# A change to a kernel

A Trainium2 kernel in raw Bass. Each change is traced through the code before it is run; then its result is given, and at the end why.

## The inputs

From the reference program:

~~~python
D_MODEL = 2048
BATCH = 1
SEQ = 512
DEPTH = 2
N_MIXERS = 2
BLOCK = 128
NEG_INF = -1e30
RMS_EPS = 1e-6
FOX_HEAD_DIM = 64
FOX_HEADS = D_MODEL // FOX_HEAD_DIM
FOX_WIDTH = FOX_HEADS * FOX_HEAD_DIM
FOX_IN = 4 * FOX_WIDTH + FOX_HEADS
SWA_HEAD_DIM = 64
SWA_Q_HEADS = D_MODEL // SWA_HEAD_DIM
SWA_KV_HEADS = SWA_Q_HEADS // 8
SWA_GROUP = SWA_Q_HEADS // SWA_KV_HEADS
SWA_WINDOW = 128
SWA_WIDTH = SWA_Q_HEADS * SWA_HEAD_DIM
SWA_KV_WIDTH = SWA_KV_HEADS * SWA_HEAD_DIM
SWA_IN = 2 * SWA_WIDTH + 2 * SWA_KV_WIDTH
ROPE_THETA = 500000.0
ROT_DIM = SWA_HEAD_DIM // 4
N_FOX_LAYERS = (DEPTH + 1) // 2
N_SWA_LAYERS = DEPTH // 2
DEPTH_2 = 1
CHUNK = 64
D_RWKV = D_MODEL // 2
D_HGRN = D_MODEL - D_RWKV
RWKV_HEAD = 64
RWKV_HEADS = D_RWKV // RWKV_HEAD
DECAY_RANK = max(32, int(round(1.8 * D_RWKV ** 0.5 / 32)) * 32)
A_RANK = max(32, int(round(1.8 * D_RWKV ** 0.5 / 32)) * 32)
VRES_RANK = max(32, int(round(1.3 * D_RWKV ** 0.5 / 32)) * 32)
HGRN_EXPAND = 128
def setup_inputs(seed=0):
    out = dict(first_inputs(seed))
    for name, value in second_inputs(seed + 1).items():
        if name != "x":
            out[name + "_2"] = value
    return out
def setup_inputs(seed=0):
    import zlib
    import numpy as np
    out = dict(_drawn_inputs(seed))
    spreads = {}
    factors = {'norm_g': 6.604,
     'swa_sinks': 34.329,
     'final_g': 2.683,
     'w_decay_up_2': 8.0,
     'a0_2': 7.577,
     'a_up_2': 2.82,
     'k_k_2': 45.332,
     'k_a_2': 6.186,
     'ln_x_w_2': 20.57,
     'ln_x_b_2': 47.664,
     'g_norm_w_2': 15.595,
     'ln_b_2': 2.809}
    for name, (base, spread) in spreads.items():
        noise = np.random.default_rng([zlib.crc32(name.encode()), seed]).standard_normal(out[name].shape)
        drawn = base * np.exp(spread * noise) if base else spread * noise
        out[name] = __import__('jax').numpy.asarray(drawn.astype(out[name].dtype))
    for name, factor in factors.items():
        out[name] = (out[name] * factor).astype(out[name].dtype)
    return out
~~~

## The kernel

This version passes the check below. Parts that the changes do not touch are left out, as marked.

~~~python
from contextlib import ExitStack
import numpy as np
import concourse.bass as bass
from concourse import mybir
F32 = mybir.dt.float32
F32R = mybir.dt.float32r
BF16 = mybir.dt.bfloat16
U8 = mybir.dt.uint8
ALU = mybir.AluOpType
ACT = mybir.ActivationFunctionType
AX_X = mybir.AxisListType.X
P = 128
D = 2048
SEQ = 512
TT = SEQ // P
KT = D // P
N = 512
HD = 64
GROUPS = D // N
GH = N // HD
HEADS = D // HD
PAIRS = HEADS // 2
# ... lines 23 to 31 left out
ROT = 8
# ... lines 33 to 42 left out
FOX0, OUT0 = 0, PAIRS
# ... lines 44 to 56 left out
WORDS = 54848
# ... lines 58 to 61 left out
def build(nc, a, out):
    with ExitStack() as ctx:
        def sb(name, shape, dt=F32):
            return ctx.enter_context(nc.sbuf_tensor(name, shape, dt))
        def sem(name):
            return ctx.enter_context(nc.semaphore(name))
# ... lines 68 to 73 left out
        mc, mc_split = twin("mc", WORDS - 32768)
        banks = [ctx.enter_context(nc.psum_tensor(f"bank{b}", [P, N], F32)) for b in range(8)]
# ... lines 76 to 84 left out
        class Carve:
            def __init__(self, region, at_=0):
                self.region, self.at = region, at_
            def __call__(self, *shape, dt=F32):
                n = int(np.prod(shape))
                words = n if dt == F32 else (n * 2 + 3) // 4
                v = self.region[:, self.at:self.at + words]
                self.at += words
                assert self.at <= self.region.shape[1], self.at
                if dt != F32:
                    v = v.bitcast(dt)
                names = "abcd"[:len(shape)]
                if len(shape) > 1:
                    v = v.rearrange(f"p ({' '.join(names)}) -> p {' '.join(names)}",
                                    **{x: s for x, s in zip(names, shape)})
                return v
# ... lines 101 to 110 left out
        eps = {e: small[:, 12 + k:13 + k] for k, e in enumerate((RMS_EPS, LN_EPS, GN_EPS, HGRN_EPS))}
        def programs():
            h_hi, h_lo = [ma_split[:, x:x + 8192].rearrange("p (k s) -> p k s", k=KT) for x in (0, 8192)]
            y_hi, y_lo = [mb_split[:, x:x + 8192].rearrange("p (k s) -> p k s", k=KT) for x in (0, 8192)]
            x_chan = mb[:, 0:8192].rearrange("p (k s) -> p k s", k=KT)
# ... lines 116 to 125 stand in the diff
            pt_at = fx.at
# ... lines 127 to 135 stand in the diff
            scratch.at = pt_at
            f0, f1, f2, f3 = [scratch(SEQ) for _ in range(4)]
            sx = Carve(area, SEQ)
            kvtok, kzs, qtok = sx(TT, N), sx(SEQ), sx(TT, N)
            sx.at += SEQ
            o_raw = qtok.rearrange("p t n -> p (t n)").rearrange("p (c s) -> p c s", c=4)
            sprob, sprobt, sgs = sx(2, 2, 2 * P), sx(2, 2, 2 * P), sx(2, SEQ)
            assert sx.at <= 8704
            rope_at = sx.at - 4 * SEQ
            kdup = sgs[:, 0, :].rearrange("p (t n) -> p t n", t=TT)
            diag = sgs[:, 1, :].rearrange("p (t n) -> p t n", t=TT)
            sx.at = 8704
# ... lines 148 to 155 left out
            junk = prob[:, 0, :]
# ... lines 157 to 159 left out
            bank_free = [sem(f"bank_free{j}") for j in range(4)]
# ... lines 161 to 163 left out
            gains_in = sem("gains_in")
            par_in, rope_in, zeroed, wfg_ready, f_done = (sem("params_in"), sem("rope_in"), sem("zeroed"), sem("w_f_scaled"),
                                                          sem("f_done"))
# ... lines 167 to 172 stand in the diff
            res_in = [sem("res_in0"), sem("res_in1")]
            x1_turned, x1_sq, x1_stored = sem("x1_turned"), sem("x1_squared"), sem("x1_stored")
            ss_ready, rstd_ready, diag_ready = sem("row_squares"), sem("rstd_ready"), sem("diag_ready")
# ... lines 176 to 181 left out
            S_BANK, T_BANK, O_BANK = (banks[4], banks[5]), banks[6], banks[7]
# ... lines 183 to 192 left out
            def products(pe, b, lhs_w, act_hi, act_lo, needs, slot0=None, tiles=range(4)):
                for kt in range(KT):
# ... lines 195 to 200 left out
                    for j in tiles:
                        c = slice(j * P, (j + 1) * P)
                        if kt == 0 and b:
                            pe.wait_ge(bank_free[j], freed(b, j))
                        if lhs_w:
                            mm = pe.matmul(banks[j][:], wh[:, c], act_hi[:, kt, :], start=(kt == 0), stop=False)
                            pe.matmul(banks[j][:], wl[:, c], act_hi[:, kt, :], start=False, stop=False)
                            last = pe.matmul(banks[j][:], wh[:, c], act_lo[:, kt, :], start=False, stop=(kt == KT - 1))
                        else:
                            mm = pe.matmul(banks[j][:], act_hi[:, kt, c], wh, start=(kt == 0), stop=False)
                            pe.matmul(banks[j][:], act_hi[:, kt, c], wl, start=False, stop=False)
                            last = pe.matmul(banks[j][:], act_lo[:, kt, c], wh, start=False, stop=(kt == KT - 1))
# ... lines 213 to 216 left out
                        yield 4 * kt + j
            def fox_scores(pe, c, k):
                n, e, b = 8 * c + k, k // TT, k % TT
# ... lines 220 to 231 stand in the diff
                pe.wait_ge(p_norm, n + 1)
                if n:
                    pe.wait_ge(t_out, n)
                for kb in range(k % TT + 1):
# ... lines 236 to 242 stand in the diff
                    pe.wait_ge(f_abs, 1)
                for t in range(TT):
                    mm = pe.transpose(O_BANK[:, t * P:(t + 1) * P], v_raw[:, t * P:(t + 1) * P], ident[:])
                mm.then_inc(v_turned, 1)
            def fox_values(pe, c):
                pe.wait_ge(t_out, 8 * c + 8)
                pe.wait_ge(v_out, c + 1)
                for kb in range(TT):
                    for e in range(2):
                        hs = slice(e * HD, (e + 1) * HD)
                        mm = pe.matmul(O_BANK[hs, kb * P:SEQ], vt[:, kb, hs], probts[e][:, kb, kb * P:SEQ],
# ... lines 254 to 261 stand in the diff
                                fox_v(pe, c)
                            if k == 9:
                                fox_values(pe, c)
                            if k < 8:
                                fox_scores(pe, c, k)
                            if 1 <= k <= 8:
                                fox_turn(pe, c, k - 1)
            def x_block(b):
                return (0, b - OUT0 - 1) if OUT0 < b <= KV else (1, b - OUT1 - 1) if OUT1 < b <= RW0 else None
            def x_turn_side(pe, b, s):
                layer, n = x_block(b)
                first = KT * layer
                if s < 2:
                    for cc in (2 * s, 2 * s + 1):
                        for t in range(TT):
                            pe.wait_ge(bank_free[t], b)
# ... lines 278 to 287 left out
            def x_turn_act(act, b, s):
# ... lines 289 to 298 left out
                elif s == 2:
                    for t in range(TT):
                        if layer + n + t:
                            act.wait_ge(x1_sq, first + 4 * n + t)
                        act.activation(junk, xb[n % 2][:, t, :], ACT.Square, accum_out=ssq[:, t, n:n + 1]).then_inc(x1_sq, 1)
                if n == 3 and s == 3:
                    act.wait_ge(ss_ready, layer + 1)
                    act.activation(root4, ss4, ACT.Sqrt, bias=eps[RMS_EPS], scale=1.0 / D).then_inc(rb_root, 1)
                if n == 3 and s == 5:
                    act.wait_ge(ss_done, layer + 2)
                    act.activation(rb, banks[4][:], ACT.Copy).then_inc(rb_ready, 1)
# ... lines 310 to 354 left out
            def swa_scores(pe, g, k):
# ... lines 356 to 362 left out
                for b in (k % TT, k % TT + 1):
# ... lines 364 to 366 left out
                    for e in range(2):
                        hs = slice(e * HD, (e + 1) * HD)
                        pe.matmul(to(b, e), qt[hs, p, b * P:(b + 1) * P], kzs[hs, k0:k1], start=False, stop=True
                                  ).then_inc(s_done, 1)
            def swa_turn(pe, g, k):
# ... lines 372 to 381 left out
                mm.then_inc(t_done, 1)
            def swa_values(pe, g, k):
                n, p, b = UNITS0 + 16 * g + k, k // TT, k % TT
                pe.wait_ge(t_out, n + 1)
                if b == 0:
                    pe.wait_ge(o_out, PAIRS + 4 * g + p)
# ... lines 388 to 401 left out
            def first_pe(pe):
                for b in range(RW0):
                    if b == 1:
                        pe.wait_ge(consts_in, CONSTS)
                    def needs(kt):
# ... lines 407 to 412 left out
                        if b in (OUT0, OUT1):
                            pe.wait_ge(y_hi_ready, KT * (b == OUT1) + kt + 1)
                            pe.wait_ge(y_lo_ready, KT * (b == OUT1) + kt + 1)
                    outp = OUT0 <= b < KV or b >= OUT1
                    by_channel = b < OUT0 or SWA0 <= b < OUT1 and (b - SWA0) % 2 == 1
                    g = (b - SWA0) // 2
                    for point in products(pe, b, by_channel, y_hi if outp else h_hi, y_lo if outp else h_lo, needs):
                        s = point // 8
                        if SWA0 <= b <= OUT1:
# ... lines 422 to 431 stand in the diff
                            swa_turn_pe(pe, g, s)
                    if b == 0:
                        pe.wait_ge(zeroed, 2)
# ... lines 435 to 437 left out
                        for kt in range(KT):
                            mm = pe.matmul(O_BANK[0:HEADS, :], w_f[:, kt, :], x_chan[:, kt, :], start=(kt == 0),
                                           stop=(kt == KT - 1))
                        mm.then_inc(f_done, 1)
            def split_act(act, s):
                if s < TOTAL_SLOTS:
# ... lines 444 to 446 left out
                    act.activation(w_high[:, s % NH, :, :], w_raw[:, s % NR, :, :], ACT.Copy).then_inc(w_hi, 1)
            def fox_step_act(act, c, k):
                n = 8 * c + k
                if k < 8:
                    nk = (k % TT + 1) * P
                    act.wait_ge(max_ready, n + 1)
                    if n >= 2:
                        act.wait_ge(t_done, n - 1)
                    act.activation(prob[:, n % 2, 0:nk], S_BANK[n % 2][:, 0:nk], ACT.Exp, bias=nmax[:, k:k + 1],
                                   accum_out=rsum[:, k:k + 1]).then_inc(p_exp, 1)
                if k == 3:
                    act.wait_ge(v_turned, c + 1)
                    act.activation(vt.rearrange("p t n -> p (t n)"), O_BANK[:], ACT.Copy).then_inc(v_out, 1)
                if 1 <= k <= 8 and k % 2:
                    fox_turn_out(act, c, k - 1)
# ... lines 462 to 467 stand in the diff
                to = probts[k // TT][:, 0:b + 1, b * P:(b + 1) * P]
                frm = T_BANK[:, 0:(b + 1) * P].rearrange("p (k q) -> p k q", q=P)
                (eng.tensor_copy(to, frm) if eng is nc.vector else eng.activation(to, frm, ACT.Copy)).then_inc(t_out, 1)
            def swa_step_act(act, g, k):
                n, p, b = UNITS0 + 16 * g + k, k // TT, k % TT
                if k < 16:
                    nk = count(b)
                    i = 2 * (n % 4)
                    act.wait_ge(max_ready, n + 2 - n % 2)
                    act.wait_ge(t_done, n - 1)
# ... lines 478 to 485 left out
                if k >= 5 and k % 4 == 1:
                    p = (k - 5) // 4
                    act.wait_ge(pv_done, HEADS + 16 * g + 4 * p + 4)
                    act.activation(o_raw[:, p, :], O_BANK[:], ACT.Copy).then_inc(o_out, 1)
            def swa_turn_out(eng, g, k):
                n, b = UNITS0 + 16 * g + k, k % TT
                nk = count(b)
                eng.wait_ge(t_done, n + 1)
                if n - UNITS0 >= 2:
                    eng.wait_ge(pv_done, HEADS + n - UNITS0 - 1)
                to, frm = sprobt[:, n % 2, :, 0:nk], two(T_BANK[:], nk)
                (eng.tensor_copy(to, frm) if eng is nc.vector else eng.activation(to, frm, ACT.Copy)).then_inc(t_out, 1)
            def swa_y_act(act, g, p):
                act.wait_ge(wy, 4 * g + p + 1)
                act.activation(y_hi[:, 4 * g + p, :], sgate[:, p, :], ACT.Copy).then_inc(y_hi_ready, 1)
# ... lines 501 to 504 left out
            def swa_turned_act(act, g):
                if g == 0:
                    act.wait_ge(x1_stored, 16 * GROUPS)
                for ct in (0, 2):
                    act.wait_ge(q_turned, 4 * g + ct + 1)
                    act.activation(qt[:, ct, :], S_BANK[0][:], ACT.Copy).then_inc(q_out[0], 1)
                act.wait_ge(k_turned, g + 1)
                act.activation(kzs[0:HD, :], T_BANK[0:HD, :], ACT.Copy).then_inc(k_out[0], 1)
            def first_act(act):
                act.wait_ge(zeroed, 1)
# ... lines 515 to 517 left out
                for b in range(RW0):
                    g = (b - SWA0) // 2
                    for s in range(BLOCK_SLOTS):
                        if b == 0:
                            for kt in ((0, 1, 2, 3) if s == 0 else (2 * s + 2, 2 * s + 3) if s < 7 else ()):
# ... lines 523 to 525 left out
                                    act.wait_ge(x_in[kt // 2], 16)
                                act.activation(h_hi[:, kt, :], x_chan[:, kt, :], ACT.Copy,
                                               scale=gains_t[:, 0, kt:kt + 1]).then_inc(h_hi_ready, 1)
                                if kt >= 3:
# ... lines 530 to 535 stand in the diff
                                if 0 <= c < PAIRS:
# ... lines 537 to 549 stand in the diff
                            if (b - SWA0) % 2 == 1 and b < OUT1:
                                if s == 1:
                                    swa_turned_act(act, g)
                                for k in swa_steps(g, s):
                                    swa_step_act(act, g, k)
                            elif g >= 1:
                                if s == 0:
                                    for p in range(4):
                                        act.wait_ge(bank_free[p], b)
# ... lines 559 to 565 left out
                    if b == 0:
                        act.wait_ge(consts_in, CONSTS)
                        act.wait_ge(ss_done, 1)
                        act.activation(rb, T_BANK[:], ACT.Sqrt, bias=eps[RMS_EPS], scale=1.0 / D).then_inc(rb_root, 1)
                    if b == KV:
                        act.wait_ge(rstd_ready, 1)
                        for t in range(TT):
                            act.wait_ge(gemm_done, 4 * b + t + 1)
                            act.activation(kvtok[:, t, :], banks[t][:], ACT.Copy, scale=rstd4[:, t:t + 1]
                                           ).then_inc(bank_free[t], 1)
                    if SWA0 <= b < OUT1 and (b - SWA0) % 2 == 0:
# ... lines 577 to 579 left out
                        for t in (0, 2):
                            act.wait_ge(gemm_done, 4 * b + t + 1)
                            act.activation(qtok[:, t, :], banks[t][:], ACT.Copy, scale=rstd8[:, t:t + 1]
                                           ).then_inc(bank_free[t], 1)
            def split_dve(dve, s):
                if s < TOTAL_SLOTS:
                    dve.wait_ge(w_hi, s + 1)
                    dve.tensor_tensor(w_low[:, s % NR, :, :], w_raw[:, s % NR, :, :], w_high[:, s % NH, :, :].bitcast(F32),
                                      ALU.subtract).then_inc(w_lo, 1)
            def fox_step_dve(dve, st, c, k):
                n = 8 * c + k
                if k < 8:
                    nk = (k % TT + 1) * P
                    dve.wait_ge(s_done, n + 1)
# ... lines 594 to 602 left out
                if k == 9:
                    dve.wait_ge(pv_done, 2 * c + 2)
                    dve.wait_ge(gate_ready, c + 1)
                    dve.tensor_tensor(gate2[:, c % 2, :], O_BANK[:], gate2[:, c % 2, :], ALU.mult).then_inc(o_out, 1)
                    dve.wait_ge(y_hi_ready, c + 1)
                    dve.tensor_tensor(y_lo[:, c, :], gate2[:, c % 2, :], y_hi[:, c, :].bitcast(F32), ALU.subtract
                                      ).then_inc(y_lo_ready, 1)
            def fox_take(dve, st, c):
                if c == 0:
                    dve.wait_ge(rb_root, 1)
                    dve.reciprocal(rb, rb).then_inc(rb_ready, 1)
# ... lines 614 to 632 stand in the diff
            def forget_dve(dve, st):
                h = slice(0, HEADS)
                dve.wait_ge(f_done, 1)
                dve.tensor_tensor(f0[h, :], O_BANK[h, :], rb[h, :], ALU.mult).then_inc(f_abs, 1)
                dve.wait_ge(f_abs, 1)
                st(dve.tensor_scalar(f0[h, :], f0[h, :], b_f[h, :], None, ALU.add))
                st(dve.tensor_scalar(f1[h, :], f0[h, :], -1.0, None, ALU.mult))
                dve.tensor_tensor(f1[h, :], f1[h, :], f0[h, :], ALU.max).then_inc(f_abs, 1)
                st(dve.tensor_scalar(f2[h, :], f0[h, :], 0.0, None, ALU.min))
# ... lines 642 to 648 stand in the diff
                sn = sin_.unsqueeze(2).broadcast_to([P, TT, heads, ROT])
                v = [r[:, 0:TT * heads * ROT].rearrange("p (t h r) -> p t h r", t=TT, h=heads) for r in ropes]
                st(dve.tensor_tensor(v[0], x1, cs, ALU.mult))
# ... lines 652 to 654 left out
                st(dve.tensor_tensor(x1, v[0], v[1], ALU.subtract))
                return dve.tensor_tensor(x2, v[2], v[3], ALU.add)
            def swa_max(dve, st, g, k):
                n, p, b = UNITS0 + 16 * g + k, k // TT, k % TT
                i = slice(2 * (n % 4), 2 * (n % 4) + 2)
                h = slice(GH * g + 2 * p, GH * g + 2 * p + 2)
                for e in range(2):
                    dve.wait_ge(s_done, UNITS0 + 2 * (n - n % 2 - UNITS0) + 4)
# ... lines 663 to 667 left out
                dve.tensor_tensor(esink[:, i], nmax2[:, i], sinkb[:, h], ALU.add).then_inc(sink_in, 1)
            def swa_step_dve(dve, st, g, k):
                n, p, b = UNITS0 + 16 * g + k, k // TT, k % TT
                i = slice(2 * (n % 4), 2 * (n % 4) + 2)
                if k < 16:
                    nk = count(b)
# ... lines 674 to 678 left out
                if k < 16:
# ... lines 680 to 683 left out
                    dve.tensor_tensor(sprob[:, n % 2, :, 0:nk], sprob[:, n % 2, :, 0:nk],
                                      rden[:, i].unsqueeze(2).broadcast_to([P, 2, nk]), ALU.mult).then_inc(p_norm, 1)
            def swa_turned_dve(dve, g):
# ... lines 687 to 692 left out
                dve.tensor_copy(kzs[HD:P, :], T_BANK[HD:P, :]).then_inc(k_out[1], 1)
            def swa_y_dve(dve, g, p):
                dve.wait_ge(o_out, PAIRS + 4 * g + p + 1)
                dve.wait_ge(wgate, 4 * g + p + 1)
                dve.tensor_tensor(sgate[:, p, :], sgate[:, p, :], o_raw[:, p, :], ALU.mult).then_inc(wy, 1)
                dve.wait_ge(y_hi_ready, KT + 4 * g + p + 1)
                dve.tensor_tensor(y_lo[:, 4 * g + p, :], sgate[:, p, :], y_hi[:, 4 * g + p, :].bitcast(F32), ALU.subtract
# ... lines 700 to 709 stand in the diff
                    g = (b - SWA0) // 2
                    for s in range(BLOCK_SLOTS):
                        if b == 0:
                            for kt in ((0, 1, 2, 3) if s == 0 else (2 * s + 2, 2 * s + 3) if s < 7 else ()):
# ... lines 714 to 716 left out
                                dve.scalar_tensor_tensor(h_lo[:, kt, :], x_chan[:, kt, :], gains_t[:, 0, kt:kt + 1],
                                                         h_hi[:, kt, :].bitcast(F32), ALU.mult, ALU.subtract
                                                         ).then_inc(h_lo_ready, 1)
                                if kt:
                                    dve.wait_ge(sq_ready, kt + 1)
# ... lines 722 to 727 stand in the diff
                            dve.tensor_tensor(w_f, w_f, gains_t[:, 0, :].unsqueeze(2).broadcast_to([P, KT, HEADS]), ALU.mult
                                              ).then_inc(wfg_ready, 1)
                            st(dve.tensor_scalar(nsinkb, sinkb, -1.0, None, ALU.mult))
                        if b == 1 and s == 0:
                            dve.wait_ge(consts_in, CONSTS)
                        if b <= OUT0 + 1:
                            for c in (b - 2, b - 1):
                                if 0 <= c < PAIRS:
# ... lines 736 to 743 left out
                        if SWA0 <= b <= OUT1:
                            if b == SWA0 and s == 0:
                                dve.wait_ge(rope_in, 32)
                                for t in range(TT):
                                    dve.wait_ge(bank_free[t], KV + 1)
# ... lines 749 to 766 left out
                        if s == BLOCK_SLOTS - 1:
                            if b < OUT0:
                                fox_take(dve, st, b)
                            elif OUT0 <= b < KV or b >= OUT1:
                                n = b - (OUT0 if b < KV else OUT1)
                                dve.wait_ge(res_in[n % 2], 16 * (n // 2 + 1 + 2 * (b >= OUT1)))
                                for t in range(TT):
                                    dve.wait_ge(gemm_done, 4 * b + t + 1)
                                    to = xb[n % 2][:, t, :]
                                    dve.tensor_tensor(to, banks[t][:], to, ALU.add).then_inc(bank_free[t], 1)
                            elif b >= SWA0 and (b - SWA0) % 2 == 0:
                                for t in (1, 3):
                                    dve.wait_ge(gemm_done, 4 * b + t + 1)
                                    dve.tensor_scalar(qtok[:, t, :], banks[t][:], rstd8[:, t:t + 1], None, ALU.mult
                                                      ).then_inc(bank_free[t], 1)
                                for t in (0, 2):
                                    dve.wait_ge(bank_free[t], b + 1)
                                for t in (1, 3):
                                    dve.wait_ge(bank_free[t], b + 1)
# ... lines 786 to 791 left out
                            elif b >= SWA0:
                                dve.wait_ge(rb_ready, 2)
                                for p in range(4):
                                    dve.wait_ge(gemm_done, 4 * b + p + 1)
                                    dve.tensor_tensor(sgate[:, p, :], banks[p][:], rb, ALU.mult).then_inc(bank_free[p], 1)
            def first_sp(sp):
# ... lines 798 to 801 left out
                for to, frm in ((ident[:], "ident"), (identb[:], "identb"), (maskb[:], "maskb"), (small[:, 12:16], "eps"),
                                (tril4[:], "tril4"), (lmaskt[:], "lmaskt")):
                    sp.dma_start(to, a[frm]).then_inc(consts_in, 16)
# ... lines 805 to 809 left out
            def first_pool(pool):
                pool.dma_start(gains_t[:], a["gains_t"]).then_inc(gains_in, 16)
                pool.wait_ge(x_in[2], 16)
                pool.dma_start(w_f, a["w_f"]).then_inc(par_in, 16)
                pool.dma_start(b_f[0:HEADS, :], a["b_f"]).then_inc(par_in, 16)
                pool.dma_start(sinkb, a["sinks"].broadcast_to([P, HEADS])).then_inc(par_in, 16)
# ... lines 816 to 828 stand in the diff
                    for t in range(TT):
                        pool.wait_ge(bank_free[t], OUT0 + n + 1)
                    pool.dma_start(x1_rows[:, :, n * N:(n + 1) * N], xb[n % 2]).then_inc(x1_stored, 16)
                    if n < 2:
# ... lines 833 to 835 left out
                        pool.dma_start(xb[n], x_rows[:, :, (n + 2) * N:(n + 3) * N]).then_inc(res_in[n], 16)
                pool.wait_ge(x1_stored, 16 * GROUPS)
                pool.wait_ge(y_lo_ready, 2 * KT)
                for n in range(2):
                    pool.dma_start(xb[n], x1_rows[:, :, n * N:(n + 1) * N]).then_inc(res_in[n], 16)
                second_params(pool)
                for n in range(GROUPS):
                    for t in range(TT):
                        pool.wait_ge(bank_free[t], OUT1 + n + 1)
                    pool.dma_start(x2_rows[:, :, n * N:(n + 1) * N], xb[n % 2]).then_inc(x1_stored, 16)
                    if n < 2:
# ... lines 847 to 849 left out
                        pool.dma_start(xb[n], x1_rows[:, :, (n + 2) * N:(n + 3) * N]).then_inc(res_in[n], 16)
# ... lines 851 to 873 left out
            raw = mb[:, t_at:t_at + 4 * (SEQ + 1)].rearrange("p (j s) -> p j s", j=4)
# ... lines 875 to 920 left out
            PART_B, CHUNKS = 8, 12
# ... lines 922 to 951 left out
            D_BANK = banks[7]
# ... lines 953 to 977 left out
            C_BANK = {name: banks[b] for name, b, _ in CHUNK if b}
# ... lines 979 to 1029 left out
            def chunk_pe(pe, u, i):
                if i < 4:
# ... lines 1032 to 1039 left out
                    for half, x in enumerate((bt, kt_)):
                        for h in range(2):
                            hs = slice(h * HD, (h + 1) * HD)
# ... lines 1043 to 1071 left out
                elif i % 3 == 1:
# ... lines 1073 to 1075 left out
                    for h in range(2):
                        hs = slice(h * HD, (h + 1) * HD)
                        mm = pe.matmul(C_BANK[f"U{c}"][:, hs], xt[:, 2 * c + h, :], r0s[:, hs], start=True, stop=True)
                    mm.then_inc(c_pe, 1)
                elif i % 3 == 2:
# ... lines 1081 to 1086 left out
                    bank = C_BANK[f"O{c}"]
                    if c:
                        pe.matmul(bank[:, 0:P], ar[:, c, 1, :], stbd, start=True, stop=False)
                    for h in range(2):
                        hs = slice(h * HD, (h + 1) * HD)
# ... lines 1092 to 1095 left out
                    if c < NCH - 1:
                        bank = C_BANK[f"S{c}"]
# ... lines 1098 to 1103 left out
            def chunk_r(pe, u, c):
                if c == 0:
                    c_wait(pe, "act", u - 1, f"R{NCH - 1}")
                bank = C_BANK[f"R{c}"]
                if c:
                    pe.matmul(bank[:, 0:P], ar[:, c, 0, :], stbd, start=True, stop=False)
                for h in range(2):
                    hs = slice(h * HD, (h + 1) * HD)
# ... lines 1112 to 1114 left out
            def hg_pe(pe, h, m):
# ... lines 1116 to 1120 left out
                if 8 <= m < 16:
# ... lines 1122 to 1125 left out
                    to, frm = four(D_BANK[:]), four(rhs)
                    if lv < LEVELS:
                        to, frm = halves(to, lv)[1], halves(frm, lv)[1]
# ... lines 1129 to 1190 left out
            def rw_act(act, st, u, k):
# ... lines 1192 to 1218 left out
                if k in (PART_B + 2, PART_B + 3):
                    to, frm = ((bt, kk), (kt_, ksh))[k - PART_B - 2]
# ... lines 1221 to 1236 left out
            def chunk_act(act, u, i):
                if 4 <= i < 13 and (i - 4) % 3 < 2:
                    lv, part = FIRST_LEVEL + (i - 4) // 3, (i - 4) % 3
                    for p in range(2):
                        name = f"{'XW'[part]}{lv}{p}"
                        c_wait(act, "pe", u, name)
                        to, frm = xw[:, 4 * p:4 * p + 4, :], four(C_BANK[name][:])
                        if part:
                            to, frm = halves(to, lv)[0], halves(frm, lv)[0]
# ... lines 1246 to 1380 left out
            def rw_dve(dve, st, u, k):
# ... lines 1382 to 1432 left out
                f3 = ft.rearrange("p (x d) -> p x d", d=HD)
# ... lines 1434 to 1508 left out
            def hg_dve(dve, st, h, m):
# ... lines 1510 to 1540 left out
                if 8 <= m < 16:
                    d_wait(dve, "hg", h, m)
                    lv, to, frm = m - 8, att, four(D_BANK[:])
                    if lv < LEVELS:
                        to, frm = halves(to, lv)[1], halves(frm, lv)[1]
# ... lines 1546 to 1699 left out
            def second_pool(pool):
# ... lines 1701 to 1724 left out
                for n in range(GROUPS):
                    if n >= 2:
                        for t in range(TT):
                            pool.wait_ge(bank_free[t], freed(OUT2 + n - 1, t))
                    pool.dma_start(xr[n % 2], x2_rows[:, :, n * N:(n + 1) * N]).then_inc(x2_in[n % 2], 16)
                    pool.dma_start(gb[n % 2], a["final_g"][:, n * N:(n + 1) * N].broadcast_to([P, N])).then_inc(x2_in[n % 2], 16)
                    if n == 1:
                        c_wait(pool, "act", UNITS - 1, f"O{NCH - 1}")
                        pool.dma_start(ln_w, a["ln"][0:1, :].broadcast_to([P, D])).then_inc(ln_in, 16)
                        pool.dma_start(ln_b, a["ln"][1:2, :].broadcast_to([P, D])).then_inc(ln_in, 16)
            def norm_pool(pool):
                pool.wait_ge(ln_in, 32)
                for t in range(TT - 1):
                    for half in range(2):
                        c = slice(half * D // 2, (half + 1) * D // 2)
                        pool.wait_ge(ln_times, 2 * t + half + 1)
                        pool.tensor_tensor(x3[:, t, c], x3[:, t, c], ln_b[:, c], ALU.add).then_inc(ln_ready, 1)
# ... lines 1742 to 1777 left out
def kernel(**inputs):
# ... lines 1779 to 1782 left out
    fw, sw, w2 = x["fox_w_in"][0], x["swa_w_in"][0], x["w_in_2"][0]
    lo, hi = 4 * RW, 4 * RW + 2 * RANK
    def blocks(w):
# ... lines 1786 to 1792 stand in the diff
        blocks(sw[:, D:D + 2 * GROUPS * HD]), blocks(np.concatenate(swa, axis=2).reshape(D, -1)),
        blocks(x["swa_w_out"][0])])
    rw = blocks(np.concatenate([w2[:, j * RW:(j + 1) * RW].reshape(D, UNITS, 1, P) for j in range(4)], axis=2).reshape(D, -1))
    hg = blocks(np.concatenate([w2[:, hi + j * RW:hi + (j + 1) * RW].reshape(D, UNITS, 1, P) for j in range(4)], axis=2
                               ).reshape(D, -1))
    rw, hg = [v.reshape(UNITS, BLOCK_SLOTS, P, 2 * N) for v in (rw, hg)]
    wa = w2[:, lo:hi].reshape(2, 8, P, P).transpose(0, 2, 1, 3).reshape(2, P, 2 * N)
# ... lines 1800 to 1802 left out
    parts += [hg[UNITS - 2], hg[UNITS - 1], blocks(x["w_out_2"][0].reshape(KT, P, D)[Y_ORDER].reshape(D, D))]
# ... lines 1804 to 1854 left out
~~~

## The check

Each version is built for the chip and then run in the instruction-level simulator with its race detector on. The run must end, and the outputs must be finite and agree with the reference within bounds. A version can fail by a data race, a semaphore race, a deadlock, NaN or inf, wrong values, a read of memory that it has not written, or a refusal by the build. The simulator fills memory that was never written with NaN and refuses most reads of bytes that still belong to an earlier tile.

## Change 1, to the kernel above

~~~diff
--- before.py
+++ after.py
@@ -116,10 +116,17 @@
             HI_AT, AREA_AT = NR * 1024, (NR + NH) * 1024
             w_raw, w_low = [m[:, 0:HI_AT].rearrange("p (s k n) -> p s k n", s=NR, k=2) for m in (mc, mc_split)]
             w_high = mc_split[:, HI_AT:AREA_AT].rearrange("p (s k n) -> p s k n", s=NH, k=2)
-            area = mc[:, AREA_AT:WORDS - 32768]
+            area, area_split = [m[:, AREA_AT:WORDS - 32768] for m in (mc, mc_split)]
             fx = Carve(area)
             rb = fx(SEQ)
-            f_c, qz, kz, vt, gate2 = fx(SEQ), fx(2, SEQ), fx(2, SEQ), fx(TT, P), fx(2, SEQ)
+            f_c = area_split[:, fx.at:fx.at + SEQ]
+            fx.at += SEQ
+            q_ones, k_sums = [area_split[:, fx.at + 2 * SEQ * i:fx.at + 2 * SEQ * (i + 1)].rearrange("p (e n) -> p e n", e=2)
+                              for i in range(2)]
+            ones_sums = area_split[:, fx.at:fx.at + 4 * SEQ].bitcast(F32)
+            ones_rows = ones_sums[:, 0:2 * SEQ].rearrange("p (e n) -> p e n", e=2)
+            fx.at += 4 * SEQ
+            vt, gate2 = fx(TT, P), fx(2, SEQ)
             v_raw, sig = fx(SEQ), fx(SEQ)
             p_at = fx.at
             prob = fx(2, SEQ)
@@ -127,9 +134,14 @@
             probt = fx(TT, SEQ)
             assert fx.at <= 8704
             fx.at = 8704
+            q_both, k_twice = [area_split[:, fx.at + 2 * SEQ * i:fx.at + 2 * SEQ * (i + 1)].rearrange("p (e n) -> p e n", e=2)
+                               for i in range(2)]
             xb = [fx(TT, N) for _ in range(2)]
+            q_raw32 = prob[:, 0, :]
+            fx.at += 2 * TT * ROT
+            k_raw32 = fx(SEQ)
             probts = [probt, xb[1]]
-            scratch = Carve(area, p_at)
+            scratch = Carve(area, p_at + SEQ)
             w_f = scratch(KT, HEADS)
             scratch.at = pt_at
             acc, sq = scratch(SEQ), scratch(2, SEQ)
@@ -167,6 +179,7 @@
             f_abs, f_log, fc_ready, fc_in = sem("f_abs"), sem("f_log"), sem("f_sums"), sem("f_rows_in")
             sig_done, gate_ready = sem("gate_sigmoid"), sem("gate_ready")
             v_turned, v_out = sem("v_turned"), sem("v_out")
+            qk_hi, qk_lo, qk_copied = sem("qk_high"), sem("qk_low"), sem("qk_copied")
             s_done, max_ready, p_exp, p_norm = sem("scores"), sem("row_max"), sem("p_exp"), sem("p_normed")
             t_done, t_out, pv_done, o_out = sem("p_turned"), sem("p_turned_out"), sem("values"), sem("o_out")
             y_hi_ready, y_lo_ready = sem("y_high"), sem("y_low")
@@ -220,12 +233,15 @@
                 nk = (b + 1) * P
                 bank = S_BANK[n % 2]
                 if k == 0:
-                    pe.wait_ge(bank_free[2], FOX0 + c + 1)
-                    pe.wait_ge(bank_free[3], FOX0 + c + 1)
-                    pe.wait_ge(fc_in, 32 * (c + 1))
+                    pe.wait_ge(qk_hi, 4 * c + 4)
+                    pe.wait_ge(qk_lo, 4 * c + 4)
+                    pe.wait_ge(qk_copied, 4 * c + 4)
+                    pe.wait_ge(fc_in, 64 * (c + 1))
                 if n >= 2:
                     pe.wait_ge(p_exp, n - 1)
-                pe.matmul(bank[:, 0:nk], qz[:, e, b * P:(b + 1) * P], kz[:, e, 0:nk], start=True, stop=False)
+                w = max(nk, 2 * P)
+                pe.matmul(bank[:, 0:w], q_both[:, e, b * P:(b + 1) * P], k_twice[:, e, 0:w], start=True, stop=False)
+                pe.matmul(bank[:, 0:w], q_ones[:, e, b * P:(b + 1) * P], k_sums[:, e, 0:w], start=False, stop=False)
                 pe.matmul(bank[:, nk - P:nk], identb[:], maskb[:, P:2 * P], start=False, stop=True).then_inc(s_done, 1)
             def fox_turn(pe, c, k):
                 n = 8 * c + k
@@ -236,7 +252,7 @@
                     mm = pe.transpose(T_BANK[:, kb * P:(kb + 1) * P], prob[:, n % 2, kb * P:(kb + 1) * P], ident[:])
                 mm.then_inc(t_done, 1)
             def fox_v(pe, c):
-                pe.wait_ge(bank_free[0], FOX0 + c + 1)
+                pe.wait_ge(bank_free[2], FOX0 + c + 1)
                 if c:
                     pe.wait_ge(o_out, c)
                 else:
@@ -254,8 +270,8 @@
                                        start=(kb == 0), stop=(kb == TT - 1))
                         if kb == TT - 1:
                             mm.then_inc(pv_done, 1)
-            def fox_pe_side(pe, b, s):
-                for c in (b - 2, b - 1):
+            def fox_pe_side(pe, b, s, pairs):
+                for c in pairs:
                     if 0 <= c < PAIRS:
                         for k in steps_at(c, s + 8 * (b - 1 - c)):
                             if k == 3:
@@ -422,10 +438,12 @@
                             behind = (b - SWA0) % 2 == 0 or b == OUT1
                             for k in swa_steps(g - behind, 8 * behind + s, (point % 8,)) if g >= behind else ():
                                 swa_step_pe(pe, g - behind, k)
+                        if point == 7 and b <= OUT0:
+                            fox_pe_side(pe, b, s, (b - 1,))
                         if point % 8 != 3:
                             continue
                         if b <= OUT0 + 1:
-                            fox_pe_side(pe, b, s)
+                            fox_pe_side(pe, b, s, (b - 2, b - 1) if s else (b - 2,))
                         if x_block(b):
                             x_turn_side(pe, b, s)
                         if SWA0 <= b < OUT1 and (b - SWA0) % 2 == 1 and s < 2:
@@ -462,6 +480,12 @@
                 if k == 9:
                     act.wait_ge(o_out, c + 1)
                     act.activation(y_hi[:, c, :], gate2[:, c % 2, :], ACT.Copy).then_inc(y_hi_ready, 1)
+            def fox_high(act, c):
+                for raw, to, taken in ((q_raw32, q_ones, bank_free[0]), (k_raw32, k_twice, bank_free[1])):
+                    act.wait_ge(taken, FOX0 + c + 1)
+                    for e in range(2):
+                        hs = slice(e * HD, (e + 1) * HD)
+                        act.activation(to[hs, e, :], raw[hs, :], ACT.Copy).then_inc(qk_hi, 1)
             def fox_turn_out(eng, c, k):
                 n, b = 8 * c + k, k % TT
                 eng.wait_ge(t_done, n + 1)
@@ -530,6 +554,8 @@
                                     act.wait_ge(acc_ready, kt - 2)
                                 act.activation(acc if kt == 0 else sq[:, kt % 2, :], x_chan[:, kt, :],
                                                ACT.Square).then_inc(sq_ready, 1)
+                        if 1 <= b <= OUT0 and s == 0:
+                            fox_high(act, b - 1)
                         split_act(act, BLOCK_SLOTS * b + s + LEAD)
                         if b <= OUT0 + 1:
                             for c in (b - 2, b - 1):
@@ -537,13 +563,15 @@
                                     for k in steps_at(c, s + 8 * (b - 1 - c)):
                                         fox_step_act(act, c, k)
                             if 1 <= b <= OUT0 and s == 0:
-                                act.wait_ge(bank_free[1], b)
+                                act.wait_ge(bank_free[3], b)
                                 act.activation(sig, gate2[:, (b - 1) % 2, :], ACT.Sigmoid).then_inc(sig_done, 1)
                         if b == 1 and s == 0:
                             act.wait_ge(f_abs, 2)
                             act.activation(f1[0:HEADS, :], f1[0:HEADS, :], ACT.Exp, scale=-1.0).then_inc(f_log, 1)
                             act.wait_ge(f_log, 1)
                             act.activation(f1[0:HEADS, :], f1[0:HEADS, :], ACT.Ln, bias=1.0).then_inc(f_log, 1)
+                            act.wait_ge(fc_ready, 1)
+                            act.activation(f_c[0:HEADS, :], f0[0:HEADS, :], ACT.Copy).then_inc(f_log, 1)
                         if x_block(b):
                             x_turn_act(act, b, s)
                         if SWA0 <= b <= OUT1:
@@ -614,19 +642,24 @@
                     dve.wait_ge(rb_ready, 1)
                 dve.wait_ge(gemm_done, 4 * c + 1)
                 if c:
-                    dve.wait_ge(v_turned, c)
-                dve.tensor_tensor(v_raw, banks[0][:], rb, ALU.mult).then_inc(bank_free[0], 1)
+                    dve.wait_ge(s_done, 8 * c)
+                    dve.wait_ge(t_done, 8 * c - 1)
+                dve.scalar_tensor_tensor(q_raw32, banks[0][:], 0.125, rb, ALU.mult, ALU.mult).then_inc(bank_free[0], 1)
                 dve.wait_ge(gemm_done, 4 * c + 2)
-                dve.tensor_tensor(gate2[:, c % 2, :], banks[1][:], rb, ALU.mult).then_inc(bank_free[1], 1)
+                dve.tensor_tensor(k_raw32, banks[1][:], rb, ALU.mult).then_inc(bank_free[1], 1)
                 dve.wait_ge(gemm_done, 4 * c + 3)
                 if c:
-                    dve.wait_ge(s_done, 8 * c)
-                st(dve.tensor_tensor(kz[0:HD, 0, :], banks[2][0:HD, :], rb[0:HD, :], ALU.mult))
-                dve.tensor_tensor(kz[HD:P, 1, :], banks[2][HD:P, :], rb[HD:P, :], ALU.mult).then_inc(bank_free[2], 1)
+                    dve.wait_ge(v_turned, c)
+                dve.tensor_tensor(v_raw, banks[2][:], rb, ALU.mult).then_inc(bank_free[2], 1)
                 dve.wait_ge(gemm_done, 4 * c + 4)
-                st(dve.scalar_tensor_tensor(qz[0:HD, 0, :], banks[3][0:HD, :], 0.125, rb[0:HD, :], ALU.mult, ALU.mult))
-                dve.scalar_tensor_tensor(qz[HD:P, 1, :], banks[3][HD:P, :], 0.125, rb[HD:P, :], ALU.mult, ALU.mult
-                                         ).then_inc(bank_free[3], 1)
+                dve.tensor_tensor(gate2[:, c % 2, :], banks[3][:], rb, ALU.mult).then_inc(bank_free[3], 1)
+            def fox_low(dve, c):
+                for i, (raw, high, to) in enumerate(((q_raw32, q_ones, q_both), (k_raw32, k_twice, k_sums))):
+                    for e in range(2):
+                        hs = slice(e * HD, (e + 1) * HD)
+                        at = slice((1 - e) * HD, (2 - e) * HD) if to is q_both else hs
+                        dve.wait_ge(qk_hi, 4 * c + 2 * i + e + 1)
+                        dve.tensor_tensor(to[at, e, :], raw[hs, :], high[hs, e, :].bitcast(F32), ALU.subtract).then_inc(qk_lo, 1)
             def fox_gate(dve, c):
                 dve.wait_ge(sig_done, c + 1)
                 dve.tensor_tensor(gate2[:, c % 2, :], gate2[:, c % 2, :], sig, ALU.mult).then_inc(gate_ready, 1)
@@ -642,7 +675,9 @@
                 st(dve.memset(f3[h, :], 1.0))
                 dve.wait_ge(f_log, 2)
                 st(dve.tensor_tensor(f2[h, :], f1[h, :], f2[h, :], ALU.subtract))
-                dve.tensor_tensor_scan(f_c[h, :], f3[h, :], f2[h, :], 0.0, ALU.mult, ALU.add).then_inc(fc_ready, 1)
+                dve.tensor_tensor_scan(f0[h, :], f3[h, :], f2[h, :], 0.0, ALU.mult, ALU.add).then_inc(fc_ready, 1)
+                dve.wait_ge(f_log, 3)
+                dve.tensor_tensor(f_c[HEADS:2 * HEADS, :], f0[h, :], f_c[h, :].bitcast(F32), ALU.subtract).then_inc(fc_ready, 1)
             def rope(dve, st, x, heads):
                 x1, x2 = x[:, :, :, 0:ROT], x[:, :, :, ROT:2 * ROT]
                 cs = cos_.unsqueeze(2).broadcast_to([P, TT, heads, ROT])
@@ -700,10 +735,9 @@
                                   ).then_inc(y_lo_ready, 1)
             def first_dve(dve, st):
                 dve.memset(ones[:], 1.0).then_inc(zeroed, 1)
-                st(dve.memset(kz, 0.0))
-                st(dve.memset(qz, 0.0))
-                st(dve.memset(qz[HD:HD + 1, 0, :], 1.0))
-                dve.memset(qz[0:1, 1, :], 1.0).then_inc(zeroed, 1)
+                st(dve.memset(ones_sums, 0.0))
+                st(dve.memset(ones_rows[HD:HD + 2, 0, :], 1.0))
+                dve.memset(ones_rows[0:2, 1, :], 1.0).then_inc(zeroed, 1)
                 split_dve(dve, 0)
                 dve.wait_ge(gains_in, 16)
                 for b in range(RW0):
@@ -722,6 +756,8 @@
                                     if kt >= 2:
                                         dve.wait_ge(acc_ready, kt - 1)
                                     dve.tensor_tensor(acc, acc, sq[:, kt % 2, :], ALU.add).then_inc(acc_ready, 1)
+                        if 1 <= b <= OUT0 and s == 0:
+                            fox_low(dve, b - 1)
                         split_dve(dve, BLOCK_SLOTS * b + s + LEAD)
                         if b == 0 and s == 4:
                             dve.wait_ge(par_in, 16 * 3)
@@ -816,13 +852,22 @@
                 pool.dma_start(cos_, a["cos"]).then_inc(rope_in, 16)
                 pool.dma_start(sin_, a["sin"]).then_inc(rope_in, 16)
                 x_rows, x1_rows, x2_rows = [a[k].rearrange("(t p) n -> p t n", p=P) for k in ("x", "x1", "x2")]
-                pool.dma_start(xb[0], x_rows[:, :, 0:N]).then_inc(res_in[0], 16)
-                pool.wait_ge(fc_ready, 1)
+                pool.wait_ge(fc_ready, 2)
                 for c in range(PAIRS):
                     if c:
                         pool.wait_ge(s_done, 8 * c)
-                    pool.dma_start(kz[HD:HD + 1, 0, :], f_c[2 * c:2 * c + 1, :]).then_inc(fc_in, 16)
-                    pool.dma_start(kz[0:1, 1, :], f_c[2 * c + 1:2 * c + 2, :]).then_inc(fc_in, 16)
+                    for e in range(2):
+                        for i in range(2):
+                            row, frm = (1 - e) * HD + i, HEADS * i + 2 * c + e
+                            pool.dma_start(k_sums[row:row + 1, e, :], f_c[frm:frm + 1, :]).then_inc(fc_in, 16)
+                    for raw, to, taken in ((q_raw32, q_both, bank_free[0]), (k_raw32, k_twice, bank_free[1])):
+                        pool.wait_ge(taken, FOX0 + c + 1)
+                        for e in range(2):
+                            hs = slice(e * HD, (e + 1) * HD)
+                            at = slice((1 - e) * HD, (2 - e) * HD) if to is k_twice else hs
+                            pool.tensor_copy(to[at, e, :], raw[hs, :]).then_inc(qk_copied, 1)
+                pool.wait_ge(s_done, 8 * PAIRS)
+                pool.dma_start(xb[0], x_rows[:, :, 0:N]).then_inc(res_in[0], 16)
                 pool.wait_ge(pv_done, HEADS)
                 pool.dma_start(xb[1], x_rows[:, :, N:2 * N]).then_inc(res_in[1], 16)
                 for n in range(GROUPS):
@@ -1786,7 +1831,7 @@
         k, n = w.shape
         v = w.reshape(KT // 2, 2, P, n // N, N).transpose(3, 0, 2, 1, 4)
         return v.reshape(-1, P, 2 * N)
-    pair = [fw[:, j * D:(j + 1) * D].reshape(D, PAIRS, 1, P) for j in (2, 3, 1, 0)]
+    pair = [fw[:, j * D:(j + 1) * D].reshape(D, PAIRS, 1, P) for j in range(4)]
     swa = [sw[:, j:j + D].reshape(D, GROUPS, 1, N) for j in (0, D + 2 * GROUPS * HD)]
     w1 = np.concatenate([
         blocks(np.concatenate(pair, axis=2).reshape(D, -1)), blocks(x["fox_w_out"][0]),
~~~

### Trace

1. The hunks, in order.
- Carve: `f_c`, `q_ones`, `k_sums`, `q_both`, `k_twice` become `area_split` views; `q_both`, `k_twice` alias `xb[0]`; `q_raw32 = prob[:, 0, :]`; `k_raw32` is new; `w_f` moves to `prob[:, 1]`.
- Semaphores `qk_hi`, `qk_lo`, `qk_copied`.
- `fox_scores`: new waits, two matmuls of width `w`.
- `fox_v` waits on `bank_free[2]`.
- `fox_pe_side` takes `pairs`; an extra call at `point == 7`.
- `fox_high` on ACT, at `s == 0`; the sigmoid waits on `bank_free[3]`; ACT copies `f0` into `f_c`.
- `fox_take`: banks 0..3 are now q, k, v, gate; `fox_low` is new; `forget_dve` writes the low rows of `f_c`.
- `first_dve` memsets; Pool issues four row DMAs and four copies per pair; the `xb[0]` load moves later.
- Host column order `range(4)`.

2. Layout in words of `area`: `rb` 0, `f_c` 512, `q_ones` 1024, `k_sums` 2048, `vt` 3072, `gate2` 3584, `v_raw` 4608, `sig` 5120, `prob` 5632, `probt` 6656 to 8704, as before. `q_both` 8704 and `k_twice` 9728 end at 10752, exactly `xb[0]`. `xb[1]` ends at 12800; `k_raw32` is 12864 to 13376, past 64 skipped words. `NR`, `NH` and the other carves from 8704 are left out, so the total cannot be formed. Host order q, k, v, gate matches banks 0 to 3.

3. Arithmetic, head `e = 0`. `q_both` rows 0:64 come from Pool's copy of `q_raw32` (high), rows 64:128 from `fox_low` (low); `k_twice` holds the high part of k in both halves. The first matmul gives qh·kh + ql·kh. `q_ones` rows 0:64 are qh, rows 64, 65 are 1, the rest 0; `k_sums` rows 0:64 are kl, rows 64, 65 are `f_c` rows `2c` and `32 + 2c`. The sum is qh·kl + f high + f low. For `e = 1` the halves swap and `row` is 0, 1, matching `ones_rows[0:2, 1, :]`. Every row read is written or zeroed. With `b = 0`, `w = 256` exceeds `nk = 128`; the extra columns read written `k_twice` and the Exp reads only `0:nk`.

4. Counts. `qk_hi`, `qk_lo`, `qk_copied` each gain 4 per pair from one engine: waits of 4 at c = 0, 32 at c = 7, 64 at c = 15 are reached. `fc_in` gains 64 per pair; pair c+1's DMAs follow `s_done >= 8(c+1)`, so `64 * (c + 1)` has one meaning. `f_log` reaches 3 and `fc_ready` 2.

5. Reuse across pairs. `fox_take` writes `q_raw32` after `s_done >= 8c` and `t_done >= 8c - 1`; the last user of `prob[:, 0]` is n = 8c − 2, whose turn gives `t_done = 8c - 1`. Earlier raw readers precede pair c−1's scores. ACT's and Pool's copies write after `bank_free >= c + 1`, hence after `s_done >= 8c`. The Exp at k = 0 overwrites `q_raw32` only after `max_ready`, which follows `s_done`, which follows all three `qk` waits. `xb[0]` loads after `s_done >= 128`. These all close.

6. A cycle at block 1, `s == 0`? DVE runs `fox_low(dve, 0)` first, needing `qk_hi`; ACT's `fox_high` needs only `bank_free[0]`, `[1]` from block 0. ACT then blocks on `f_abs >= 2` and `fc_ready >= 1`. Where `forget_dve` is called, and `steps_at`, are left out. PE's step 0 of pair b−1 moves from point 3 to point 7, later in the same slot; no printed wait forms a cycle.

7. DVE inputs by quadrant. In `fox_low`, `raw[hs, :]` and `high[hs, e, :]` start on the same partition, and only the output shifts by 64; in `forget_dve` both inputs start at 0, the output at 32. The Trainium skill's "VectorE: DVE Perf Modes" states that the back end compares the start partitions of the SBUF inputs, so this refusal does not arise. The source of Pool's shifted copy into `k_twice[at, e, :]` was written by DVE under `bank_free[1]`, not by a preceding Pool instruction.

8. Dtype of the new views. `area_split` is cut from `mc_split`. Readers in the passing code write `w_high[...].bitcast(F32)` and `y_hi[...].bitcast(F32)`, and `ones_sums` is `area_split[...].bitcast(F32)`, so the split twin is not float32; `F32R` is the imported alternative. `q_ones`, `k_sums`, `f_c` are therefore float32r. Does each writer of a float32r matmul operand write it under that name? ACT, DVE and Pool copies do. The memsets do not: `st(dve.memset(ones_sums, 0.0))` and the `ones_rows` lines write through the float32 view, while PE reads those rows as `q_ones` and `k_sums`. Every printed matmul on split operands in the passing code reads data written under the split name. Whether the build refuses an operand produced under float32, the Trainium skill does not say. The values 0 and 1 are exact either way, so this stays an open risk of refusal.

9. The row DMAs. `pool.dma_start(k_sums[row:row + 1, e, :], f_c[frm:frm + 1, :])` has float32r on both sides. The Trainium skill's "DMA: Bandwidth & Descriptors" states that a float32r destination always counts as a cast, which only the GpSimd queue may issue. Pool issues it, which is legal. Sources: rows 0:32 by ACT (`f_log` 3, which DVE awaits), rows 32:64 by DVE; `pool.wait_ge(fc_ready, 2)` covers both.

10. Memsets against later writers. The last memset increments `zeroed` to 2, and `ones_rows[0:2, 1]` is disjoint from ACT's rows `64:128` of `e = 1`. The zeroing of `ones_sums` is closed by `st`, and all later writers follow DVE increments issued after it. PE waits on `zeroed >= 2` in block 0.

11. `f0` reuse. The scan now writes `f0`. Its earlier DVE readers are the `max`, which increments `f_abs` without `st`, and the `min` under `st`. DVE then waits for `f_log >= 2`, which follows ACT's wait on `f_abs >= 2`, so the `max` has completed. ACT reads `f0` after `fc_ready >= 1`. `f0` aliases `probt`, first written at `fox_turn_out` after the scores, which follow `fc_in` and so both readers.

12. `w_f` now lies in `prob[:, 1]`, first overwritten by the Exp at n = 1, after PE scores that depend through `fc_in` on `f_done`. `junk` shares `prob[:, 0]` but is used from block `OUT0 + 1`, behind ACT's own last Exp and later steps, unchanged by the diff. `forget_dve`'s final subtract and `fox_low` carry their own `wait_ge` on ACT's counts.

13. Weighing. No printed line gives a race, an unmet wait or an unwritten read on any schedule. The possible faults: a refusal over float32 memsets feeding float32r matmuls (step 8), then a space or overlap fault at `k_raw32` behind unprinted carves. Neither is shown. The riskiest new access is the write of `q_raw32` over `prob[:, 0]`, closed by `dve.wait_ge(t_done, 8 * c - 1)`. The forecast is a pass, with moderate confidence.

Verdict before the run: it passes the check (chance of passing: 57 in 100).

### Result

The version passed the check. It also gave the right result on a Trainium2 chip.

## Why change 1 passed

A near version read memory that it had not written, or went out of bounds:

~~~text
RuntimeError: Attempt to read data for sbuf tensor mc_split (id: 11) accessed memory that's potentially conflicting with
  - mc (line 69, 
~~~

From that version to this one:

~~~diff
--- before.py
+++ after.py
@@ -124,5 +124,5 @@
             q_ones, k_sums = [area_split[:, fx.at + 2 * SEQ * i:fx.at + 2 * SEQ * (i + 1)].rearrange("p (e n) -> p e n", e=2)
                               for i in range(2)]
-            ones_sums = area[:, fx.at:fx.at + 4 * SEQ]
+            ones_sums = area_split[:, fx.at:fx.at + 4 * SEQ].bitcast(F32)
             ones_rows = ones_sums[:, 0:2 * SEQ].rearrange("p (e n) -> p e n", e=2)
             fx.at += 4 * SEQ
~~~

The most fragile place was the constant rows of `q_ones` and `k_sums`. The score matmul `pe.matmul(bank[:, 0:w], q_ones[:, e, ...], k_sums[:, e, 0:w], ...)` reads all 128 partitions under the name `mc_split`. In `q_ones`, the 64 partitions outside `hs` for each `e` have only the memsets as writers. In `k_sums`, the row DMAs refill 2 of those 64, and the other 62 come only from `st(dve.memset(ones_sums, 0.0))`.

The line that keeps this right is `ones_sums = area_split[:, fx.at:fx.at + 4 * SEQ].bitcast(F32)`. The bitcast changes the dtype of the access, but the tensor stays `mc_split`.

The near version cut `ones_sums` from `area`, so the same 2048 words were written as `mc`. Its message reports a read of `mc_split` from memory that conflicts with `mc`. The reading instruction is not printed; it is likely that second matmul, at its first use.

The rule comes from the message and the check: the simulator refuses most reads, under its twin, of bytes last written under one tensor. The near version on a chip: not run. Its addresses, values and waits are the same, so the fault likely belongs to the simulator alone. In the passing version the DVE memsets also precede every `bank_free` and `fc_ready` increment that the later writers on ACT and Pool await.

The trace in hindsight. The verdict was right, but its main doubt was misplaced: step 8 examined the deciding line and read a safeguard as a risk. Step 8 is right that the memsets write through a float32 view, but false where "The memsets do not" sets them apart from data "written under the split name": `ones_sums` is a bitcast of `area_split`, so the memsets write `mc_split`; only the dtype differs. Step 13 ranked that doubt first and named `q_raw32` as riskiest, missing the `mc` against `mc_split` ownership. Steps 2 to 5 recount correctly. Step 11's list of earlier readers of `f0` omits the add of `b_f` and the multiply by `-1.0`; both are closed by `st`, so its conclusion holds. The result settles both open doubts: the build accepts float32 memsets feeding these matmuls, and `k_raw32` fits. Steps 2 and 6 rested on left-out lines; step 8 inferred float32r from the import, since `twin` is left out.

To carry over. Where two tensors cover the same SBUF bytes, as `mc` and `mc_split` do, check that every writer of an operand, memsets of constant rows included, uses a view of the tensor that the reader names. A `bitcast` of that view keeps the tensor; a slice of the twin does not, and the simulator refuses most such reads.
